# A change to a kernel

A Trainium2 kernel in Tile. Each change is traced through the code before it is run; then its result is given, and at the end why.

## The inputs

From the reference program:

~~~python
D_MODEL = 1024
BATCH = 1
SEQ = 512
DEPTH = 2
GRID_W = 64
CTX_LEN = 256
N_EVEN = (DEPTH + 1) // 2
N_ODD = DEPTH // 2
S5_WIDTH = D_MODEL // 2
S5_GROUP = 16
S5_GROUPS = S5_WIDTH // S5_GROUP
S5_STATE = 64
NA_WIDTH = D_MODEL - S5_WIDTH
NA_HEAD_DIM = 64
NA_HEADS = NA_WIDTH // NA_HEAD_DIM
NA_WIN_R = 8
NA_WIN_C = 16
IN_WIDTH = S5_WIDTH + 3 * NA_WIDTH
MIX_WIDTH = S5_WIDTH + NA_WIDTH
D_FF = 4 * D_MODEL
N_MOD = 6
EPS = 1e-6
NEG_INF = -1e30
kernel_name = 'hybrid_s5_natten_fnet_dit_trunk'
_drawn_inputs = setup_inputs
def setup_inputs(seed: int = 0) -> dict:
    key = jax.random.key(seed)
    ks = jax.random.split(key, 24)
    f32 = jnp.float32
    def nrm(k, shape, std):
        return jax.random.normal(k, shape, f32) * std
    G, P, H = S5_GROUPS, S5_STATE, S5_GROUP
    x = nrm(ks[0], (BATCH, SEQ, D_MODEL), 1.0)
    c = nrm(ks[1], (BATCH, D_MODEL), 1.0)
    ctx = nrm(ks[2], (BATCH, CTX_LEN, D_MODEL), 1.0)
    c_ctx = nrm(ks[3], (D_MODEL,), 1.0)
    w_mod = nrm(ks[4], (DEPTH, D_MODEL, N_MOD * D_MODEL), 0.5 * D_MODEL ** -0.5)
    b_mod = nrm(ks[5], (DEPTH, N_MOD * D_MODEL), 0.02)
    norm_g = 1.0 + nrm(ks[6], (DEPTH, 4, D_MODEL), 0.05)
    w_in = nrm(ks[7], (N_EVEN, D_MODEL, IN_WIDTH), D_MODEL ** -0.5)
    w_out_even = nrm(ks[8], (N_EVEN, MIX_WIDTH, D_MODEL), MIX_WIDTH ** -0.5)
    s5_lam_re = -0.5 + nrm(ks[9], (N_EVEN, 2, G, P), 0.01)
    s5_lam_im = math.pi * jnp.arange(P, dtype=f32) + nrm(ks[10], (N_EVEN, 2, G, P), 0.01)
    s5_log_dt = jax.random.uniform(ks[11], (N_EVEN, 2, G), f32, minval=math.log(1e-3), maxval=math.log(1e-1))
    s5_b_re = nrm(ks[12], (N_EVEN, 2, G, P, H), (2.0 * H) ** -0.5)
    s5_b_im = nrm(ks[13], (N_EVEN, 2, G, P, H), (2.0 * H) ** -0.5)
    s5_c_re = nrm(ks[14], (N_EVEN, 2, G, H, P), (2.0 * P) ** -0.5)
    s5_c_im = nrm(ks[15], (N_EVEN, 2, G, H, P), (2.0 * P) ** -0.5)
    s5_d = nrm(ks[16], (N_EVEN, S5_WIDTH), 1.0)
    s5_w_glu = nrm(ks[17], (N_EVEN, S5_WIDTH, S5_WIDTH), S5_WIDTH ** -0.5)
    na_rpb = nrm(ks[18], (N_EVEN, NA_HEADS, 2 * NA_WIN_R - 1, 2 * NA_WIN_C - 1), 0.1)
    w_fourier = nrm(ks[19], (N_ODD, D_MODEL, D_MODEL), D_MODEL ** -0.5)
    w_ff1 = nrm(ks[20], (DEPTH, D_MODEL, D_FF), D_MODEL ** -0.5)
    w_ff2 = nrm(ks[21], (DEPTH, D_FF, D_MODEL), D_FF ** -0.5)
    return {'x': x, 'c': c, 'ctx': ctx, 'c_ctx': c_ctx, 'w_mod': w_mod, 'b_mod': b_mod, 'norm_g': norm_g,
            'w_in': w_in, 'w_out_even': w_out_even, 's5_lam_re': s5_lam_re, 's5_lam_im': s5_lam_im,
            's5_log_dt': s5_log_dt, 's5_b_re': s5_b_re, 's5_b_im': s5_b_im, 's5_c_re': s5_c_re,
            's5_c_im': s5_c_im, 's5_d': s5_d, 's5_w_glu': s5_w_glu, 'na_rpb': na_rpb,
            'w_fourier': w_fourier, 'w_ff1': w_ff1, 'w_ff2': w_ff2}
def setup_inputs(seed=0):
    import zlib
    import numpy as np
    out = dict(_drawn_inputs(seed))
    spreads = {}
    factors = {'s5_lam_re': 8.0,
     's5_b_re': 3.148,
     's5_b_im': 3.249,
     's5_c_re': 3.163,
     's5_c_im': 3.212,
     'na_rpb': 8.0}
    for name, (base, spread) in spreads.items():
        noise = np.random.default_rng([zlib.crc32(name.encode()), seed]).standard_normal(out[name].shape)
        drawn = base * np.exp(spread * noise) if base else spread * noise
        out[name] = __import__('jax').numpy.asarray(drawn.astype(out[name].dtype))
    for name, factor in factors.items():
        out[name] = (out[name] * factor).astype(out[name].dtype)
    return out
~~~

## The kernel

This version passes the check below. Parts that the changes do not touch are left out, as marked.

~~~python
import math
from contextlib import ExitStack
import concourse.bass as bass
import concourse.tile as tile
from concourse import mybir
F32 = mybir.dt.float32
F32R = mybir.dt.float32r
U32 = mybir.dt.uint32
I32 = mybir.dt.int32
AF = mybir.ActivationFunctionType
ALU = mybir.AluOpType
AX = mybir.AxisListType
PSUM = bass.MemoryType.PSUM
DRAM = bass.MemoryType.DRAM
D = 1024
S = 512
C = 256
FF = 4096
EPS = 1e-6
MULT, ADD, SUB, MAX, MIN = ALU.mult, ALU.add, ALU.subtract, ALU.max, ALU.min
MAGIC = 12582912.0
PI_LO = 3.1415925
TURN = 4294966784.0
# ... lines 24 to 28 left out
class Weights:
    SIZE = 2056
    def __init__(self, nc, raws, pairs):
        self.nc, self.pools = nc, {"wraw": raws, "whi": pairs, "wlo": pairs}
        self.n = {"wraw": 0, "whi": 0, "wlo": 0}
    def _tile(self, dt, tag, n0, n1):
        n = self.n[tag]
        self.n[tag] += 1
        pool = self.pools[tag][n % len(self.pools[tag])]
        t = pool.tile([128, self.SIZE], dt, tag=tag, name=f"{tag}{n}", bufs=self.pools[tag].count(pool))
        return t[:, 0:n0 * n1].rearrange("p (a b) -> p a b", a=n0)
    def raw(self, src, n0, n1):
        t = self._tile(F32, "wraw", n0, n1)
        if src is not None:
            self.nc.sync.dma_start(t, src)
        return t
    def slot(self, n0, n1):
        return self._tile(F32R, "whi", n0, n1), self._tile(F32R, "wlo", n0, n1)
    def split(self, t, n0, n1, pair=None):
        hi, lo = pair or self.slot(n0, n1)
        self.nc.scalar.copy(hi, t)
        self.nc.vector.tensor_tensor(lo, t, hi.bitcast(F32), SUB)
        return hi, lo
    def pair(self, src, n0, n1, pair=None):
        return self.split(self.raw(src, n0, n1), n0, n1, pair)
    def table(self, hi_lo, n0, n1):
        parts = self.slot(n0, n1)
        for t, src in zip(parts, hi_lo):
            self.nc.gpsimd.dma_start(t, src)
        return parts
def interleave(*gens):
    live = list(gens)
    while live:
        for g in list(live):
            for _ in range(g[1]):
                try:
                    next(g[0])
                except StopIteration:
                    live.remove(g)
                    break
def chain(*gens):
    for g in gens:
        yield from g
def trunk(tc, I, out, dump=None):
    nc = tc.nc
    V, A, P, T, SY = nc.vector, nc.scalar, nc.gpsimd, nc.tensor, nc.sync
    es = ExitStack()
    def pool(name, bufs=1, side=None, space=None):
        if space is DRAM:
            return tc.tile_pool(name=name, bufs=bufs, space=space)
        kw = {} if space is None else {"space": space}
        return tc.tile_pool(name=name, bufs=bufs, side=side, reuse_waits="tile", **kw)
    def mm3(ps, lh, ll, rh, rl, start, stop):
        T.matmul(ps, lh, rh, start=start, stop=False)
        T.matmul(ps, lh, rl, start=False, stop=False)
        T.matmul(ps, ll, rh, start=False, stop=stop)
    with es:
# ... lines 86 to 91 left out
        W = Weights(nc, [wp, wp], [wp, wp])
        def ps_mm(nm="mm"):
            return ps.tile([128, 512], F32, tag="mm", name=nm, bufs=6)
        def ps_t(nm="pt"):
            return ps.tile([128, 512], F32, tag="pt", name=nm, bufs=2)
        def big(tag, dt, nm, n=4096):
            return bigp.tile([128, n], dt, tag=tag, name=nm)
        sx = ExitStack()
        s5 = sx.enter_context(pool("s5", side="right"))
        K0 = s5.tile([128, 234], F32, name="K0")
# ... lines 102 to 105 left out
        ident = cst.tile([128, 128], F32, name="ident")
        A.dma_start(ident, I["ident"])
        ones = cst.tile([128, 128], F32, name="ones")
        P.memset(ones, 1.0)
        vec = cst.tile([128, 6, 8], F32, name="vec")
        A.dma_start(vec, I["vec"])
        mhalf = cst.tile([128, 1], F32, name="mhalf")
        P.memset(mhalf, -0.5)
        quart = s5.tile([128, 1], I32, name="quart")
        P.memset(quart, 1 << 30)
        nidx = s5.tile([128, 98], I32, name="nidx")
        cs = cst.tile([128, 8, 2], F32, name="cs")
        csr = s5.tile([128, 8, 4], F32R, name="csr")
        A.activation(cs, cT, AF.Tanh, scale=0.5)
# ... lines 120 to 123 left out
        def rstd(src, junk):
            ss = sml.tile([128, 1], F32, tag="ss", name="ss")
            A.activation(junk, src, AF.Square, accum_out=ss)
            ms = sml.tile([128, 1], F32, tag="ms", name="ms")
            P.tensor_scalar(ms, ss, 1.0 / D, EPS, MULT, ADD)
            r = sml.tile([128, 1], F32, tag="rstd", name="rstd")
            P.tensor_tensor(r, ms, mhalf, ALU.pow)
            return r
        def split_to(hi, lo, src):
            A.copy(hi, src)
            V.tensor_tensor(lo, src, hi.bitcast(F32), SUB)
        def gemv_sum(p, layer, slot, bias):
            acc = p.tile([128, D], F32, tag="gacc", name="gacc", bufs=1)
            if bias:
                P.memset(acc, 0.0)
                SY.dma_start(acc[0:1], I["b_mod"][layer:layer + 1, slot * D:(slot + 1) * D])
            for k2 in range(4):
                w = W.raw(I["w_mod"][layer, k2 * 256:(k2 + 1) * 256, slot * D:(slot + 1) * D]
                          .rearrange("(k p) n -> p k n", p=128), 2, D)
                for j in range(2):
                    cw = cs[:, 2 * k2 + j, 0:1]
                    if bias or k2 or j:
                        V.scalar_tensor_tensor(acc, w[:, j], cw, acc, MULT, ADD)
                    else:
                        V.tensor_scalar(acc, w[:, j], cw, None, MULT)
                yield
            return acc
        def gemv_row(p, layer, slot, dst, norm, plus):
            acc = yield from gemv_sum(p, layer, slot, True)
            SY.dma_start(dst, I["norm_g"][layer, norm:norm + 1].to_broadcast([128, D]))
            for hf in range(2):
                pg = ps_t("grow")
                cols = slice(hf * 512, hf * 512 + 512)
                T.matmul(pg, ones, acc[:, cols], start=True, stop=True)
                if plus:
                    V.scalar_tensor_tensor(dst[:, cols], pg, 1.0, dst[:, cols], ADD, MULT)
                else:
                    V.tensor_tensor(dst[:, cols], pg, dst[:, cols], MULT)
            yield
        def gemv_cols(p, layer, slot, dst, b, g):
            acc = yield from gemv_sum(p, layer, slot, False)
            pg = ps_t("gcol")
            for k in range(8):
                T.matmul(pg[:, 2 * k:2 * k + 2], acc[:, k * 128:k * 128 + 128], ones[:, 0:2], start=True, stop=True)
            if g is None:
                V.tensor_tensor(dst, pg[:, 0:16:2], vec[:, b], ADD)
            else:
                V.scalar_tensor_tensor(dst, pg[:, 0:16:2], 1.0, vec[:, b], ADD, ADD)
                V.tensor_tensor(dst, dst, vec[:, g], MULT)
            yield
# ... lines 174 to 176 left out
        XY = s5.tile([128, 2, 64, 9], F32, name="XY")
        FK = s5.tile([128, 2, 64, 8], F32, name="FK")
        Fi = s5.tile([128, 32], I32, name="Fi")
        lam8 = s5.tile([128, 32], F32, name="lam8")
        dT = s5.tile([16, 32], F32, name="dT")
        def win(i):
            return W.pair(I["w_in"][0, :, i * 256:(i + 1) * 256].rearrange("(k p) n -> p k n", p=128), 8, 256)
        def proj(dst, wh, wl, xh, xl):
            for k in range(8):
                mm3(dst, wh[:, k], wl[:, k], xh[:, k], xl[:, k], k == 0, k == 7)
# ... lines 187 to 190 left out
        def load_mod(k):
            wm = wmp.tile([128, 8, 2, 128], F32, tag="wm", name="wm")
            for s_, slot in enumerate((1, 0)):
                SY.dma_start(wm[:, :, s_], I["w_mod"][0, :, slot * D + k * 128: slot * D + (k + 1) * 128]
                             .rearrange("(k p) n -> p k n", p=128))
            return wm
        wms = {0: load_mod(0)}
        xt = []
        for t in range(6):
            src = I["xP"][t * 128:(t + 1) * 128] if t < 4 else I["ctx"][(t - 4) * 128:(t - 3) * 128]
            x_ = st1.tile([128, D], F32, name=f"xt{t}")
            (A if t % 2 else SY).dma_start(x_, src)
            xt.append(x_)
        wms[1] = load_mod(1)
        def cmul(dre, dim_, src, bre, bim, t1, t2):
            V.tensor_tensor(t1, src, bre, MULT)
            V.tensor_tensor(t2, src, bim, MULT)
            V.tensor_tensor(dre, t1[:, 0], t2[:, 1], SUB)
            V.tensor_tensor(dim_, t1[:, 1], t2[:, 0], ADD)
        with pool("s5t", side="right") as st:
            def small(nm, n=64):
                return st.tile([128, n], F32, name=nm)
            A.dma_start(dT, I["s5d"])
            A.dma_start(nidx, I["nidx"])
            xs, xn, xp = small("xs"), small("xn"), small("xp")
            def exp_small(dst, src):
                V.tensor_scalar(xs, src, 88.0, -87.0, MIN, MAX)
                V.tensor_scalar(xn, xs, 1.0 / math.log(2.0), MAGIC, MULT, ADD)
                V.tensor_scalar(xn, xn, MAGIC, None, SUB)
                V.scalar_tensor_tensor(xs, xn, -LN2A, xs, MULT, ADD)
                V.scalar_tensor_tensor(xs, xn, -LN2B, xs, MULT, ADD)
                V.tensor_scalar(xp, xs, 1.0 / 5040.0, None, MULT)
                for f in (720.0, 120.0, 24.0, 6.0, 2.0, 1.0):
                    V.scalar_tensor_tensor(xp, xp, 1.0 / f, xs, ADD, MULT)
                V.tensor_scalar(xn, xn, 8388608.0 + 127.0, None, ADD)
                V.tensor_scalar(xn.bitcast(U32), xn.bitcast(U32), 23, None, ALU.logical_shift_left)
                V.scalar_tensor_tensor(dst, xp, 1.0, xn, ADD, MULT)
# ... lines 228 to 255 left out
            pw = st.tile([128, 2, 64, 9], F32, name="pw")
# ... lines 257 to 260 left out
            t1 = st.tile([128, 2, 64, 8], F32, name="ct1")
            t2 = st.tile([128, 2, 64, 8], F32, name="ct2")
# ... lines 263 to 284 left out
            fx = st.tile([128, 2, 64], F32, name="fx")
# ... lines 286 to 293 left out
        su = drp.tile([S, 8, 98], F32, name="su")
        kd = drp.tile([8, 16, 4, 240], F32, name="kd")
        Ac = s5.tile([128, 8, 2], F32, name="Ac")
        Bc = s5.tile([128, 8, 2], F32, name="Bc")
        P.tensor_scalar(bm1, bm1, 1.0, 1.0, MULT, ADD)
        wu = [win(0), win(1)]
        for t in range(6):
            j = zp.tile([128, D], mybir.dt.bfloat16, tag="sq", name="sq", bufs=1)
            V.tensor_scalar(xt[t], xt[t], rstd(xt[t], j), None, MULT)
        pul = [ps_mm("pul") for _ in range(4)]
        def mod_cols(k):
            wm = wms.pop(k)
            wmh = wmp.tile([128, 8, 256], F32R, tag="wmh", name="wmh")
            wml = wmp.tile([128, 8, 256], F32R, tag="wml", name="wml")
# ... lines 308 to 316 left out
            gr = zp.tile([4, 256], F32, tag="gr", name="gr")
# ... lines 318 to 322 left out
        def x_cols(k):
            for i, (hi, lo, t0, n) in enumerate(((lh, ll, 0, 4), (ch, cl, 4, 2))):
                pt = ps_t("ptx")[:, 0:n * 128]
                for j in range(n):
                    T.transpose(pt[:, j * 128:j * 128 + 128], xt[t0 + j][:, k * 128:(k + 1) * 128], ident)
                z = zp.tile([128, 512], F32, tag="z", name="z")[:, 0:n * 128]
                A.activation(hi[:, k], pt, AF.Identity, bias=Bc[:, k, i:i + 1], scale=Ac[:, k, i:i + 1])
                A.activation(z, hi[:, k].bitcast(F32), AF.Identity, bias=Bc[:, k, i:i + 1], scale=-1.0)
                V.scalar_tensor_tensor(lo[:, k], pt, Ac[:, k, i:i + 1], z, MULT, ADD)
# ... lines 332 to 345 left out
        gh = gp.tile([128, 4, S], F32, name="gh")
        qT = gp.tile([128, 4, S], F32, name="qT")
        kT = gp.tile([128, 4, S], F32, name="kT")
        kcT = gp.tile([128, 4, C], F32, name="kcT")
        vl = gp.tile([128, 5, 512], F32, name="vl")
        vc = gp.tile([128, 2, 512], F32, name="vc")
        s5b = sx.enter_context(pool("s5b", side="right"))
        for mt in range(4):
            uT = s5b.tile([128, 8, 98], F32, tag=f"t{1 + mt % 2}", name="uT")
# ... lines 355 to 399 left out
        def s5_params(b):
            g0 = b * 4
            BC = s5b.tile([128, 4, 2, 4, 16], F32, tag="BC", name="BC")
            for hf in range(2):
                SY.dma_start(BC[hf * 64:hf * 64 + 64], I["s5bc"][:, b])
            R = s5b.tile([128, 2, 4, 98], I32, tag="R", name="R", bufs=2)
# ... lines 406 to 410 left out
            Q = s5b.tile([128, 2, 4, 16, 8], F32, tag="Q", name="Q")
            CA = s5b.tile([128, 2, 4, 9, 16], F32, tag="CA", name="CA", bufs=2)
            for d in range(2):
                tmp = s5b.tile([128, 576], F32, tag="qt", name="qt")[:, 0:512].rearrange("p (g h s) -> p g h s", g=4, h=16)
# ... lines 415 to 422 left out
            Qt = s5b.tile([128, 4, 2, 2, 64], F32, tag="Qt", name="Qt", bufs=2)
# ... lines 424 to 429 left out
            for d in range(2):
                tmp = s5b.tile([128, 576], F32, tag="qt", name="qt").rearrange("p (g e h) -> p g e h", g=4, e=9)
# ... lines 432 to 439 left out
            for g2 in range(2):
                kp = ps_t("kp")[0:16].rearrange("p (j d e h) -> p j d e h", j=2, d=2, e=8)
                Kh = s5b.tile([16, 2, 15, 16], F32, tag="Kh", name="Kh")
                dd = s5b.tile([16, 2, 16], F32, tag="dd", name="dd")
# ... lines 444 to 455 left out
            M = s5b.tile([128, 4, 128], F32, tag="M", name="M")
# ... lines 457 to 461 left out
        def s5_scan(b):
# ... lines 463 to 465 left out
            U = s5b.tile([128, 4, 98], F32, tag="U", name="U", bufs=2)
            SY.dma_start(U, su[g0 * 16:g0 * 16 + 64].rearrange("(g h) i j -> (h i) g j", g=4))
            dl = s5b.tile([128, 4, 66], F32, tag="dl", name="dl")
            dc = s5b.tile([128, 4, 32], F32, tag="dc", name="dc")
# ... lines 470 to 478 left out
            t1 = s5b.tile([128, 2, 4, 98], F32, tag="t1", name="t1")
            t2 = s5b.tile([128, 2, 4, 98], F32, tag="t2", name="t2")
# ... lines 481 to 484 left out
            zl = s5b.tile([128, 2, 4, 66], F32, tag="zl", name="zl")
            zc = s5b.tile([128, 2, 4, 32], F32, tag="zc", name="zc")
# ... lines 487 to 490 left out
            def scan(z, dec):
                zf, df = z.rearrange("p c g n -> p c (g n)"), dec.rearrange("p g n -> p (g n)")
                for c in range(2):
                    V.tensor_tensor_scan(zf[0:64, c], df[0:64], zf[0:64, c], 0.0, MULT, ADD)
                    V.tensor_tensor_scan(zf[64:128, c, ::-1], df[64:128, ::-1], zf[64:128, c, ::-1], 0.0, MULT, ADD)
# ... lines 496 to 500 left out
            t1 = s5b.tile([128, 2, 4, 66], F32, tag="t1", name="t1")
            t2 = s5b.tile([128, 2, 4, 66], F32, tag="t2", name="t2")
# ... lines 503 to 505 left out
            St = s5b.tile([128, 2, 4, 64], F32, tag="St", name="St")
# ... lines 507 to 516 left out
            if b % 2 == 0:
                s5_scan.y8 = s5b.tile([64, 8, 128], F32, tag="y8", name="y8")
# ... lines 519 to 529 left out
        def s5_gen():
            for b in range(8):
                yield from s5_scan(b)
                if b + 2 < 8:
                    yield from s5_params(b + 2)
# ... lines 535 to 537 left out
        wd = drp.tile([8, 5, 8, 15, 8], F32, name="wd")
# ... lines 539 to 550 left out
        def row(tag, nm):
            return rowp.tile([128, D], F32, tag=tag, name=nm)
        G1 = row("ra", "G1")
        A2, B2, A4, B4 = (rowp.tile([128, 8], F32, name=n) for n in ("A2", "B2", "A4", "B4"))
        mixx = ExitStack()
        mixp = mixx.enter_context(pool("mixp", side="right"))
        mh = mixp.tile([128, 8, S], F32R, name="mh")
        ml = mixp.tile([128, 8, S], F32R, name="ml")
        nab = mx.enter_context(pool("nab"))
        RM = big("acc", F32, "RM")
# ... lines 561 to 570 left out
        bias = []
# ... lines 572 to 579 left out
        def na_gen():
# ... lines 581 to 592 left out
            def scores(i):
# ... lines 594 to 596 left out
                if h == 0:
                    sums[ct] = sml.tile([128, 8], F32, tag="sm", name="sm")
# ... lines 599 to 604 left out
                nm = sml.tile([128, 1], F32, tag="nm", name="nm")
                V.tensor_reduce(nm, sc[:, 0:w], AX.X, MAX, negate=True)
                A.activation(pes[i % 3][:, 0:w], sc[:, 0:w], AF.Exp, bias=nm, accum_out=sums[ct][:, h:h + 1])
            def turn(i):
                pt = ps_t("ptp").rearrange("p (j n) -> p j n", j=4)
                for j, (o, _, _) in enumerate(cts[i // 8][3]):
                    T.transpose(pt[:, j], pes[i % 3][:, o:o + 128], ident)
                A.copy(pTs[i % 2], pt)
            def values(i):
                ct, h = divmod(i, 8)
                if h == 0:
                    outs[ct] = ps_mm("po").rearrange("p (h d) -> p h d", h=8)
                for j, (_, kn, vv) in enumerate(cts[ct][3]):
                    T.matmul(outs[ct][:, h], pTs[i % 2][0:kn, j], vv[:, h * 64:h * 64 + 64], start=(j == 0), stop=(j == 3))
                if h == 7:
                    rs = sml.tile([128, 8], F32, tag="rs", name="rs")
                    V.reciprocal(rs, sums[ct])
                    V.tensor_tensor(ots.rearrange("p (h d) -> p h d", h=8), outs[ct],
                                    rs[:, :, None].to_broadcast([128, 8, 64]), MULT)
            def to_mix(ct):
                pt = ps_t("pto").rearrange("p (j n) -> p j n", j=4)
                for j in range(4):
                    T.transpose(pt[:, j], ots[:, j * 128:j * 128 + 128], ident)
                split_to(mh[:, 4:8, ct * 128:ct * 128 + 128], ml[:, 4:8, ct * 128:ct * 128 + 128], pt)
            for i in range(38):
                if i < 32:
# ... lines 631 to 638 left out
        def glu_gen():
            gHL = big("acc", F32R, "gHL").rearrange("p (c k n) -> p c k n", c=2, k=4)
            gH, gL = gHL[:, 0], gHL[:, 1]
            for k in range(4):
                e1 = nab.tile([128, 512], F32, tag="e1", name="e1")
# ... lines 644 to 647 left out
                V.tensor_tensor(e1, e1, y, MULT)
                A.activation(e2, e1, AF.Tanh, scale=math.sqrt(2.0 / math.pi))
                V.scalar_tensor_tensor(y, e2, 1.0, y, ADD, MULT)
                A.activation(y, y, AF.Copy, scale=0.25)
                split_to(gH[:, k], gL[:, k], y)
                yield
            wh, wl = W.pair(I["w_glu"].rearrange("(k p) n -> p k n", p=128), 4, 512)
            yield
            for m in range(4):
# ... lines 657 to 660 left out
                tz = nab.tile([128, 512], F32, tag="e1", name="tz")
                A.activation(tz, pz, AF.Tanh)
                V.scalar_tensor_tensor(tz, tz, 1.0, gh[:, m], ADD, MULT)
                split_to(mh[:, m], ml[:, m], tz)
                yield
        def wout(i, pair=None):
            hf, kk = divmod(i, 2)
            return W.pair(I["w_out"][kk * 512:kk * 512 + 512, hf * 512:hf * 512 + 512]
                          .rearrange("(k p) n -> p k n", p=128), 4, 512, pair)
        wo = {}
        def side_gen():
            yield from gemv_row(nab, 0, 2, G1, 1, False)
            yield from gemv_cols(nab, 0, 4, A2, 0, 4)
            yield from gemv_cols(nab, 0, 3, B2, 1, None)
            for i in range(3):
                wo[i] = wout(i)
                yield
# ... lines 678 to 683 left out
        h = hp.tile([128, 4, D], F32, name="h")
        wkp = es.enter_context(pool("wkp"))
        def wide(nm):
            return wkp.tile([128, D], F32, tag="rt", name=nm, bufs=3)
        def residual(t, src, G):
            tm = wide("tm")
            V.scalar_tensor_tensor(tm, src, rstd(src, tm), G, MULT, MULT)
            V.tensor_tensor(h[:, t], h[:, t], tm, ADD)
        def normed(t):
            m = wide("m")
            V.tensor_scalar(m, h[:, t], rstd(h[:, t], m), None, MULT)
            return m
        def halves(t):
            return t.rearrange("p (c n) -> p c n", c=2)[:, :, 0:2048].rearrange("p c (k n) -> p c k n", k=8)
        def to_cols(i, ns, Ac, Bc, hi, lo):
            for k0 in range(0, 8, 2):
                pt = ps_t("ptn").rearrange("p (j n) -> p j n", j=2)
                for j in range(2):
                    k = k0 + j
                    for t in range(2):
                        T.transpose(pt[:, j, t * 128:t * 128 + 128], ns[2 * i + t][:, k * 128:(k + 1) * 128], ident)
                for j in range(2):
                    k = k0 + j
                    z = wkp.tile([128, 512], F32, tag="z", name="z", bufs=2)[:, 0:256]
                    A.activation(hi[:, i, k], pt[:, j], AF.Identity, bias=Bc[:, k:k + 1], scale=Ac[:, k:k + 1])
                    A.activation(z, hi[:, i, k].bitcast(F32), AF.Identity, bias=Bc[:, k:k + 1], scale=-1.0)
                    V.scalar_tensor_tensor(lo[:, i, k], pt[:, j], Ac[:, k:k + 1], z, MULT, ADD)
        def acc_tile(name):
            return big("acc", F32, name).rearrange("p (t d) -> p t d", t=4)
        acts = None
        def act_tile(nm):
            return acts.tile([128, 514], F32R, tag="ah", name=nm + "h", bufs=6), \
                acts.tile([128, 514], F32R, tag="al", name=nm + "l", bufs=6)
        def small_tile(dt, nm):
            return acts.tile([128, 512], dt, tag="rl", name=nm, bufs=2)
        def load1(layer, c):
            return W.pair(I["w_ff1"][layer, :, c * 256:(c + 1) * 256].rearrange("(k p) n -> p k n", p=128), 8, 256)
        def load2(layer, p_, hf):
            return W.pair(I["w_ff2"][layer, p_ * 512:(p_ + 1) * 512, hf * 512:(hf + 1) * 512]
                          .rearrange("(k p) n -> p k n", p=128), 4, 512)
        om = acc_tile("om")
        f0 = [big(t, F32R, "f0" + t, 4104) for t in ("fh", "fl")]
        wox = ExitStack()
        woe = wox.enter_context(pool("woe"))
        wo[3] = wout(3, [woe.tile([128, 4, 512], F32R, name=n) for n in ("woh", "wol")])
        def wout_mm(t, hf):
            pt = ps_mm("po")
            for k in range(8):
                wh, wl = wo[2 * hf + k // 4]
                tk = slice(t * 128, t * 128 + 128)
                mm3(pt, mh[:, k, tk], ml[:, k, tk], wh[:, k % 4], wl[:, k % 4], k == 0, k == 7)
            A.copy(om[:, t, hf * 512:hf * 512 + 512], pt)
        fh, fl = halves(f0[0]), halves(f0[1])
        ns = {}
        w1 = {}
        for t in range(4):
            SY.dma_start(h[:, t], I["xP"][t * 128:(t + 1) * 128])
        for t, hf in ((0, 0), (1, 0), (0, 1), (1, 1), (2, 0), (2, 1), (3, 0), (3, 1)):
            wout_mm(t, hf)
            if hf:
                residual(t, om[:, t], G1)
                ns[t] = normed(t)
                if t == 1:
                    to_cols(0, ns, A2, B2, fh, fl)
            if (t, hf) == (3, 0):
                w1[0] = load1(0, 0)
# ... lines 750 to 753 left out
        A1r = rw.tile([128, D], F32, name="A1r")
        G2 = rw.tile([128, D], F32, tag="rb", name="G2")
        G3 = row("ra", "G3")
        if dump:
            dump("h0a", h)
        def mlp(layer, fh, fl, w1, G, late, extra, done, tail):
            acc = acc_tile("facc")
            act = {}
            def ff1(f, half=None):
                c = f // 2
                if c not in w1:
                    w1[c] = load1(layer, c)
                wh, wl = w1[c]
                c0 = (f % 2) * 128
                n0, n1 = (0, S) if half is None else (half * 256, half * 256 + 256)
                hv_ = slice(0, 2) if half is None else slice(half, half + 1)
                pf = ps_mm("pf")[:, 0:n1 - n0]
                po = pf.rearrange("p (c n) -> p c n", n=256)
                for k in range(8):
                    mm3(po, wh[:, k, c0:c0 + 128], wl[:, k, c0:c0 + 128], fh[:, hv_, k], fl[:, hv_, k], k == 0, k == 7)
                if f not in act:
                    act[f] = act_tile("a")
                ah, al = act[f]
                rl = small_tile(F32, "rl")[:, 0:n1 - n0]
                A.activation(rl, pf, AF.Relu)
                A.activation(ah[:, n0:n1], rl, AF.Square)
                V.tensor_tensor(rl, rl, rl, MULT)
                V.tensor_tensor(al[:, n0:n1], rl, ah[:, n0:n1].bitcast(F32), SUB)
            def ff2(p_):
                ws = [load2(layer, p_, hf) for hf in range(2)]
                order = [(hf, t) for hf in range(2) for t in range(4)]
                if p_ == 7:
                    tail()
                    order = [(hf, t) for t in range(4) for hf in range(2)]
                for hf, t in order:
                    pt = ps_t("pff") if p_ == 7 and t else ps_mm("pff")
                    for j in range(4):
                        ah, al = act[p_ * 4 + j]
                        tk = slice(t * 128, t * 128 + 128)
                        mm3(pt, ah[:, tk], al[:, tk], ws[hf][0][:, j], ws[hf][1][:, j], j == 0, j == 3)
                    dst = acc[:, t, hf * 512:hf * 512 + 512]
                    if p_ == 0:
                        A.copy(dst, pt)
                    else:
                        V.tensor_tensor(dst, dst, pt, ADD)
                    if p_ == 7 and hf == 1:
                        residual(t, acc[:, t], G)
                        done(t)
            for f in range(4):
                ff1(f, 0)
                if f == 1:
                    late()
            for f in range(4):
                ff1(f, 1)
            for p_ in range(8):
                if p_ < 7:
                    ff1(4 * p_ + 4)
                ff2(p_)
                for _ in range(5):
                    next(extra, None)
                if p_ < 7:
                    for f in range(3):
                        ff1(4 * p_ + 5 + f)
            for _ in extra:
                pass
        hd = drp.tile([S, D], F32, name="hd")
        hr = drp.tile([255, D], F32, name="hr")
        hv = hd.rearrange("(r c i) d -> c r i d", c=8, i=8)
        alt = rw.tile([1, 258], F32R, name="alt")
        zero = rw.tile([1, 512], F32R, name="zero")
        x256 = rw.tile([128, 2, 4], F32R, name="x256")
        Bq = rw.tile([128, 5], F32, name="Bq")
        fo = {}
        def tables():
            al = wkp.tile([128, 512], F32, tag="z", name="al", bufs=2)[0:1, 0:258]
            SY.dma_start(al, I["alt"])
            A.copy(alt, al)
            zf = wkp.tile([128, 512], F32, tag="z", name="zf", bufs=2)[0:1]
            P.memset(zf, 0.0)
            A.copy(zero, zf)
            fo["S"] = W.table([I["tabS"][c].rearrange("(k p) n -> p k n", p=128) for c in range(2)], 4, 514)
            fo["f"] = [big(t, F32R, "f1" + t, 4104) for t in ("fh", "fl")]
        def fold_cols(q, E, m):
            V.tensor_tensor(E[:, 1:512], m[:, 1:512], m[:, 1023:512:-1], ADD)
            for i, op in enumerate((ADD, SUB)):
                V.tensor_tensor(q[:, i, 1:256], E[:, 1:256], E[:, 511:256:-1], op)
                V.tensor_tensor(q[:, i, 0:1], m[:, 0:1], m[:, 512:513], op)
        def gemv_fold(p):
            acc = yield from gemv_sum(p, 1, 0, True)
            q, E = wide("qb").rearrange("p (c n) -> p c n", c=4), wide("Eb")
            fold_cols(q, E, acc)
            pg = ps_t("gfold")
            for e in range(4):
                T.matmul(pg[:, 2 * e:2 * e + 2], q[:, e // 2, (e % 2) * 128:(e % 2) * 128 + 128], ones[:, 0:2],
                         start=True, stop=True)
            A.activation(Bq[:, 0:4], pg[:, 0:8:2], AF.Copy, scale=math.sqrt(512.0))
            T.matmul(pg[0:1, 8:10], E[:, 256:257], ones[:, 0:2], start=True, stop=True)
            A.activation(Bq[0:1, 4:5], pg[0:1, 8:9], AF.Copy, scale=math.sqrt(512.0))
            yield
        def fold(t):
            for b in range(2):
                SY.dma_start(hv[2 * t + b], h[b * 64:b * 64 + 64, t])
            m = wide("m")
            V.scalar_tensor_tensor(m, h[:, t], rstd(h[:, t], m), A1r, MULT, MULT)
            eo = wide("eo").rearrange("p (c n) -> p c n", c=2)
            q = wide("q4").rearrange("p (i n) -> p i n", i=4)
            fold_cols(q, eo[:, 0], m)
            V.tensor_tensor(eo[:, 1, 1:512], m[:, 1:512], m[:, 1023:512:-1], SUB)
            for i, op in enumerate((ADD, SUB)):
                V.tensor_tensor(q[:, 2 + i, 1:256], eo[:, 1, 1:256], eo[:, 1, 511:256:-1], op)
            A.copy(q[:, 2, 0:1], eo[:, 1, 256:257])
            P.memset(q[:, 3, 0:1], 0.0)
            split_to(x256[:, 0, t:t + 1], x256[:, 1, t:t + 1], eo[:, 0, 256:257])
            cw = slice(t * 1024, t * 1024 + 1024)
            split_to(fo["f"][0][:, cw], fo["f"][1][:, cw], q.rearrange("p i n -> p (i n)"))
        def stage1(t):
            Th, Tl = fo["S"]
            if t == 0:
                fo["P"] = [ps_mm("pst") for _ in range(5)]
                for p_ in fo["P"]:
                    T.matmul(p_, zero[:, 0:128], zero, start=True, stop=False)
            ps4, nq = fo["P"][0:4], fo["P"][4]
            def tr(dst, l, c0, c1):
                T.matmul(dst, l[0], Th[:, t, c0:c1], start=False, stop=False)
                T.matmul(dst, l[0], Tl[:, t, c0:c1], start=False, stop=False)
                T.matmul(dst, l[1], Th[:, t, c0:c1], start=False, stop=False)
            for e in range(8):
                l = [f[:, t * 1024 + e * 128:t * 1024 + e * 128 + 128] for f in fo["f"]]
                tr(ps4[e // 2][:, (e % 2) * 256:(e % 2) * 256 + 256], l, *((2, 258) if e < 4 else (258, 514)))
                if e < 4:
                    tr(nq[:, 264 + 2 * e:266 + 2 * e], l, 0, 2)
            tr(nq[0:1, 0:258], [x256[:, c, t:t + 1] for c in range(2)], 0, 258)
            if t == 3:
                for p_ in fo["P"]:
                    T.matmul(p_, zero[:, 0:128], zero, start=False, stop=True)
        def done0(t):
            if t:
                stage1(t - 1)
            fold(t)
        mlp(0, fh, fl, w1, G2, lambda: to_cols(1, ns, A2, B2, fh, fl), chain(
            gemv_row(rw, 0, 5, G2, 3, False), gemv_row(rw, 1, 1, A1r, 0, True), gemv_fold(rw),
            gemv_row(rw, 1, 2, G3, 1, False), gemv_cols(rw, 1, 4, A4, 2, 5), gemv_cols(rw, 1, 3, B4, 3, None)),
            done0, tables)
        if dump:
            dump("h0b", h)
        SY.dma_start(hr.rearrange("t (o d) -> o t d", o=2), hd[257:512].rearrange("t (o d) -> o t d", o=2)[:, ::-1])
        stage1(3)
        WF = I["w_fourier"]
        wq = {}
        def stack3(src, o, hs, ls):
            n = src.shape[1]
            f = wkp.tile([128, 512], F32, tag="z", name="s3", bufs=2)
            P.memset(f[0:65], 0.0)
            rh = small_tile(F32R, "rh")[0:1, 0:n]
            A.copy(rh, src)
            for r in hs:
                A.copy(f[r:r + 1, 0:n], rh.bitcast(F32))
            for r in ls:
                V.tensor_tensor(f[r:r + 1, 0:n], src, rh.bitcast(F32), SUB)
            A.copy(o, f[0:65, 0:n])
        def mapw(q, pair=None):
# ... lines 915 to 922 left out
            P.memset(wv[0:1, 0], 0.0)
            hi, lo = pair or W.slot(8, 256)
            ws = wide("ws").rearrange("p (k n) -> p k n", k=4)
            V.tensor_tensor(ws, wr, wv, ADD)
            split_to(hi[:, 0:4], lo[:, 0:4], ws)
            V.tensor_tensor(wr, wr, wv, SUB)
            P.memset(wr[0:1, 0], 0.0)
            split_to(hi[:, 4:8], lo[:, 4:8], wr)
            w5 = small_tile(F32, "w5")[0:1, 0:256]
            SY.dma_start(w5, WF[512:513, cols])
            wn = rw.tile([65, 256], F32R, tag="wn", name="wn", bufs=4)
            stack3(w5, wn, (0, 64), (32,))
            wq[q] = hi, lo, wn
        fo["D"] = W.table([I["tabD"][c].rearrange("(k p) n -> p k n", p=128) for c in range(2)], 2, 1026)
        mapw(0)
        ps4, nq = fo["P"][0:4], fo["P"][4]
        PE_ = [f[:, 0:1032].rearrange("p (e n) -> p e n", e=4) for f in fo["f"]]
        PS_ = [f[:, 1032:2056].rearrange("p (e n) -> p e n", e=4) for f in fo["f"]]
        for i in range(2):
            pe = ps4[i].rearrange("p (e n) -> p e n", e=2)
            V.tensor_tensor(pe[:, :, 0], pe[:, :, 0], Bq[:, 2 * i:2 * i + 2], ADD)
            split_to(PE_[0][:, 2 * i:2 * i + 2, 2:258], PE_[1][:, 2 * i:2 * i + 2, 2:258], pe)
        split_to(PE_[0][:, :, 0:2], PE_[1][:, :, 0:2], nq[:, 264:272].rearrange("p (e n) -> p e n", e=4))
        V.tensor_tensor(nq[0:1, 2:3], nq[0:1, 2:3], Bq[0:1, 4:5], ADD)
        p2 = [a[0:1, 0:258] for a in act_tile("p2")]
        split_to(p2[0], p2[1], nq[0:1, 0:258])
        for i in range(2):
            split_to(PS_[0][:, 2 * i:2 * i + 2], PS_[1][:, 2 * i:2 * i + 2],
                     ps4[2 + i].rearrange("p (e n) -> p e n", e=2))
        mapw(1, [f[:, 2056:4104].rearrange("p (k n) -> p k n", k=8) for f in fo["f"]])
        Th, Tl = fo["D"]
        def feat(dst, X, e0, c0, n, row):
            for k in range(2):
                mm3(dst, Th[:, k, c0:c0 + n], Tl[:, k, c0:c0 + n], X[0][:, e0 + k], X[1][:, e0 + k],
                    k == 0, k == 1 and not row)
            if row:
                T.matmul(dst, alt[:, c0:c0 + n], p2[0], start=False, stop=False)
                T.matmul(dst, alt[:, c0:c0 + n], p2[1], start=False, stop=True)
        AB = []
        for m_ in range(4):
            ah, al = act_tile("ab")
            even, c = m_ < 2, (m_ % 2) * 128
            pa = ps_mm("pa")[:, 0:258]
            feat(pa, PE_, 0 if even else 2, c if even else 258 + c, 128, even)
            split_to(ah[:, 0:258], al[:, 0:258], pa)
            pa = ps_mm("pa")[:, 0:256]
            feat(pa, PS_, 2 if even else 0, (770 if even else 514) + c, 128, False)
            split_to(ah[:, 258:514], al[:, 258:514], pa)
            AB.append((ah, al))
        pn = ps_mm("pn")[0:1, 0:258]
        feat(pn, PE_, 0, 256, 1, True)
        ny = rw.tile([65, 258], F32R, name="ny")
# ... lines 975 to 981 left out
        SY.dma_start(h[:, 3], hr[127:255])
        oa = acc_tile("oa")
        def stage3(q, j):
            hi, lo, wn = wq[q]
            cols = slice(q * 256, q * 256 + 256)
            ka = slice(2 + j * 128, 130 + j * 128)
            kb = slice(258 + j * 128, 386 + j * 128)
            def cospart(dst, ks):
                for m_ in range(4):
                    mm3(dst, AB[m_][0][:, ks], AB[m_][1][:, ks], hi[:, m_], lo[:, m_], m_ == 0, False)
                T.matmul(dst, ny[:, ks], wn, start=False, stop=True)
            pq = ps_mm("pq")
            for m_ in range(4):
                mm3(pq[:, 0:256], AB[m_][0][:, kb], AB[m_][1][:, kb], hi[:, 4 + m_], lo[:, 4 + m_], m_ == 0, m_ == 3)
            qs = wkp.tile([128, 512], F32, tag="z", name="qs", bufs=2)[:, 0:256]
            A.copy(qs, pq[:, 0:256])
            pp = ps_mm("pp")
            cospart(pp[:, 0:256], ka)
            V.scalar_tensor_tensor(oa[:, 2 * j, cols], qs, -1.0, pp[:, 0:256], MULT, ADD)
            V.tensor_tensor(oa[:, 2 * j + 1, cols], qs, pp[:, 0:256], ADD)
            if j == 0:
                p2 = ps_mm("p2")[0:2, 0:256]
                cospart(p2, slice(0, 2))
                A.copy(oa[0:1, 1, cols], p2[0:1])
        fh, fl = halves(fo["f"][0]), halves(fo["f"][1])
        ns, w1 = {}, {}
        for q in range(4):
            stage3(q, 0)
        for q in range(4):
            stage3(q, 1)
            if q == 0:
                w1[0] = load1(1, 0)
            if q < 2:
                residual(q, oa[:, q], G3)
                ns[q] = normed(q)
            if q == 1:
                to_cols(0, ns, A4, B4, fh, fl)
        for t in range(2, 4):
            residual(t, oa[:, t], G3)
            ns[t] = normed(t)
        if dump:
            dump("h1a", h)
        def put(t):
            SY.dma_start(out[t * 128:t * 128 + 128], h[:, t])
        G4 = rw.tile([128, D], F32, tag="rb", name="G4")
        mlp(1, fh, fl, w1, G4, lambda: to_cols(1, ns, A4, B4, fh, fl), gemv_row(rw, 1, 5, G4, 3, False), put, lambda: None)
def prepare(i):
    import numpy as np
# ... lines 1030 to 1043 left out
    k0[:, 40:104] = np.tile(i["s5_lam_re"][0].reshape(64, 64).T, (2, 1))
    k0[:, 104:168] = np.tile(i["s5_lam_im"][0].reshape(64, 64).T, (2, 1))
    k0[:, 168:232] = i["s5_log_dt"][0].reshape(1, 64)
    k0[0:4, 232:234] = np.tile(np.eye(2), (2, 1))
# ... lines 1048 to 1062 left out
    mk = np.zeros((128, 3, 256), np.float32)
    for v, ct in enumerate((0, 1, 3)):
        q, k = cq.reshape(-1, 1) + 16 * ct, ck.reshape(1, -1) + 16 * ct
        c0 = np.clip(q - 8, 0, 48)
# ... lines 1067 to 1071 left out
    def two_parts(t):
        t = t.astype(np.float32)
        m, e = np.frexp(t)
        hi = np.ldexp(np.rint(m * 4096.0) / 4096.0, e).astype(np.float32)
        return np.stack([hi, t - hi])
    def angle(p, q, n):
        return 2 * np.pi * ((p[:, None] * q[None]) % n) / n
# ... lines 1079 to 1100 left out
def kernel(**inputs):
# ... lines 1102 to 1106 left out
    aps = {k: nc.dram_tensor(k, v.shape, mybir.dt.from_np(v.dtype), kind="ExternalInput").ap()
           for k, v in arrays.items()}
    out = nc.dram_tensor("out", (S, D), F32, kind="ExternalOutput").ap()
# ... lines 1110 to 1121 left out
~~~

## The check

Each version is built for the chip and then run in the instruction-level simulator with its race detector on. The run must end, and the outputs must be finite and agree with the reference within bounds. A version can fail by a data race, a semaphore race, a deadlock, NaN or inf, wrong values, a read of memory that it has not written, or a refusal by the build. The simulator fills memory that was never written with NaN and refuses most reads of bytes that still belong to an earlier tile. Tile gives a tile its slot at its first write; tiles of one tag take their slots in the order in which the code first writes them, while other ready work may be reordered; a deadlock over slots is found when the kernel is built.

## Change 1, to the kernel above

~~~diff
--- before.py
+++ after.py
@@ -686,9 +686,9 @@
         def wide(nm):
             return wkp.tile([128, D], F32, tag="rt", name=nm, bufs=3)
         def residual(t, src, G):
-            tm = wide("tm")
-            V.scalar_tensor_tensor(tm, src, rstd(src, tm), G, MULT, MULT)
-            V.tensor_tensor(h[:, t], h[:, t], tm, ADD)
+            junk = wkp.tile([128, 512], F32, tag="z", name="sq", bufs=2).bitcast(mybir.dt.bfloat16)
+            V.scalar_tensor_tensor(src, src, rstd(src, junk), G, MULT, MULT)
+            V.tensor_tensor(h[:, t], h[:, t], src, ADD)
         def normed(t):
             m = wide("m")
             V.tensor_scalar(m, h[:, t], rstd(h[:, t], m), None, MULT)
@@ -704,10 +704,15 @@
                         T.transpose(pt[:, j, t * 128:t * 128 + 128], ns[2 * i + t][:, k * 128:(k + 1) * 128], ident)
                 for j in range(2):
                     k = k0 + j
+                    a, b = Ac[:, k:k + 1], Bc[:, k:k + 1]
                     z = wkp.tile([128, 512], F32, tag="z", name="z", bufs=2)[:, 0:256]
-                    A.activation(hi[:, i, k], pt[:, j], AF.Identity, bias=Bc[:, k:k + 1], scale=Ac[:, k:k + 1])
-                    A.activation(z, hi[:, i, k].bitcast(F32), AF.Identity, bias=Bc[:, k:k + 1], scale=-1.0)
-                    V.scalar_tensor_tensor(lo[:, i, k], pt[:, j], Ac[:, k:k + 1], z, MULT, ADD)
+                    if j:
+                        V.tensor_scalar(z, pt[:, j], a, b, MULT, ADD)
+                        split_to(hi[:, i, k], lo[:, i, k], z)
+                    else:
+                        A.activation(hi[:, i, k], pt[:, j], AF.Identity, bias=b, scale=a)
+                        A.activation(z, hi[:, i, k].bitcast(F32), AF.Identity, bias=b, scale=-1.0)
+                        V.scalar_tensor_tensor(lo[:, i, k], pt[:, j], a, z, MULT, ADD)
         def acc_tile(name):
             return big("acc", F32, name).rearrange("p (t d) -> p t d", t=4)
         acts = None
@@ -833,18 +838,20 @@
             A.copy(zero, zf)
             fo["S"] = W.table([I["tabS"][c].rearrange("(k p) n -> p k n", p=128) for c in range(2)], 4, 514)
             fo["f"] = [big(t, F32R, "f1" + t, 4104) for t in ("fh", "fl")]
-        def fold_cols(q, E, m):
+        def fold_cols(E, m):
             V.tensor_tensor(E[:, 1:512], m[:, 1:512], m[:, 1023:512:-1], ADD)
-            for i, op in enumerate((ADD, SUB)):
-                V.tensor_tensor(q[:, i, 1:256], E[:, 1:256], E[:, 511:256:-1], op)
-                V.tensor_tensor(q[:, i, 0:1], m[:, 0:1], m[:, 512:513], op)
+        def fold_again(E, m):
+            for i, op in ((1, SUB), (0, ADD)):
+                V.tensor_tensor(m[:, i * 256 + 1:i * 256 + 256], E[:, 1:256], E[:, 511:256:-1], op)
+                V.tensor_tensor(m[:, i * 256:i * 256 + 1], m[:, 0:1], m[:, 512:513], op)
         def gemv_fold(p):
             acc = yield from gemv_sum(p, 1, 0, True)
-            q, E = wide("qb").rearrange("p (c n) -> p c n", c=4), wide("Eb")
-            fold_cols(q, E, acc)
+            E = wide("Eb")
+            fold_cols(E, acc)
+            fold_again(E, acc)
             pg = ps_t("gfold")
             for e in range(4):
-                T.matmul(pg[:, 2 * e:2 * e + 2], q[:, e // 2, (e % 2) * 128:(e % 2) * 128 + 128], ones[:, 0:2],
+                T.matmul(pg[:, 2 * e:2 * e + 2], acc[:, e * 128:e * 128 + 128], ones[:, 0:2],
                          start=True, stop=True)
             A.activation(Bq[:, 0:4], pg[:, 0:8:2], AF.Copy, scale=math.sqrt(512.0))
             T.matmul(pg[0:1, 8:10], E[:, 256:257], ones[:, 0:2], start=True, stop=True)
@@ -856,16 +863,16 @@
             m = wide("m")
             V.scalar_tensor_tensor(m, h[:, t], rstd(h[:, t], m), A1r, MULT, MULT)
             eo = wide("eo").rearrange("p (c n) -> p c n", c=2)
-            q = wide("q4").rearrange("p (i n) -> p i n", i=4)
-            fold_cols(q, eo[:, 0], m)
+            fold_cols(eo[:, 0], m)
             V.tensor_tensor(eo[:, 1, 1:512], m[:, 1:512], m[:, 1023:512:-1], SUB)
-            for i, op in enumerate((ADD, SUB)):
-                V.tensor_tensor(q[:, 2 + i, 1:256], eo[:, 1, 1:256], eo[:, 1, 511:256:-1], op)
-            A.copy(q[:, 2, 0:1], eo[:, 1, 256:257])
-            P.memset(q[:, 3, 0:1], 0.0)
+            fold_again(eo[:, 0], m)
+            for i, op in ((2, ADD), (3, SUB)):
+                V.tensor_tensor(m[:, i * 256 + 1:i * 256 + 256], eo[:, 1, 1:256], eo[:, 1, 511:256:-1], op)
+            A.copy(m[:, 512:513], eo[:, 1, 256:257])
+            P.memset(m[:, 768:769], 0.0)
             split_to(x256[:, 0, t:t + 1], x256[:, 1, t:t + 1], eo[:, 0, 256:257])
             cw = slice(t * 1024, t * 1024 + 1024)
-            split_to(fo["f"][0][:, cw], fo["f"][1][:, cw], q.rearrange("p i n -> p (i n)"))
+            split_to(fo["f"][0][:, cw], fo["f"][1][:, cw], m)
         def stage1(t):
             Th, Tl = fo["S"]
             if t == 0:
@@ -887,16 +894,19 @@
                 for p_ in fo["P"]:
                     T.matmul(p_, zero[:, 0:128], zero, start=False, stop=True)
         def done0(t):
+            if t > 1:
+                stage1(t - 2)
             if t:
-                stage1(t - 1)
-            fold(t)
+                fold(t - 1)
         mlp(0, fh, fl, w1, G2, lambda: to_cols(1, ns, A2, B2, fh, fl), chain(
             gemv_row(rw, 0, 5, G2, 3, False), gemv_row(rw, 1, 1, A1r, 0, True), gemv_fold(rw),
             gemv_row(rw, 1, 2, G3, 1, False), gemv_cols(rw, 1, 4, A4, 2, 5), gemv_cols(rw, 1, 3, B4, 3, None)),
             done0, tables)
         if dump:
             dump("h0b", h)
+        fold(3)
         SY.dma_start(hr.rearrange("t (o d) -> o t d", o=2), hd[257:512].rearrange("t (o d) -> o t d", o=2)[:, ::-1])
+        stage1(2)
         stage1(3)
         WF = I["w_fourier"]
         wq = {}
@@ -1013,11 +1023,12 @@
                 w1[0] = load1(1, 0)
             if q < 2:
                 residual(q, oa[:, q], G3)
-                ns[q] = normed(q)
-            if q == 1:
-                to_cols(0, ns, A4, B4, fh, fl)
+            else:
+                ns[q - 2] = normed(q - 2)
+        residual(2, oa[:, 2], G3)
+        to_cols(0, ns, A4, B4, fh, fl)
+        residual(3, oa[:, 3], G3)
         for t in range(2, 4):
-            residual(t, oa[:, t], G3)
             ns[t] = normed(t)
         if dump:
             dump("h1a", h)
~~~

### Trace

1. The hunks, in order.
 - `residual`: no `wide` tile; junk is a tag "z" tile viewed as bf16; `src` is scaled in place and added to `h`.
 - `to_cols`: odd `j` goes through `V.tensor_scalar` into z, then `split_to`.
 - `fold_cols` is split, and the new `fold_again` writes its quarters over `m`.
 - `gemv_fold`: the matmuls read `acc`, not `q`.
 - `fold`: `m` takes the four quarters; `q4` is gone.
 - `done0` and the lines after `mlp`: fold and stage1 each run one trip later; `fold(3)` and `stage1(2)` come after.
 - Layer 1 tail: `normed(0)`, `normed(1)` run at q=2, 3; `to_cols(0)` runs after `residual(2)`.

2. `residual` junk: `[128, 512]` F32 is 2048 bytes a partition, which is 1024 bf16 elements, the width of `src` (`om[:, t]`, `acc[:, t]`, `oa[:, t]`, each D = 1024). The printed code bitcasts only between equal sizes, so the widened last dimension rests on the usual meaning of the call; any other number of elements a partition would be a build refusal. A bf16 junk with an F32 `accum_out` is already in use: `j = zp.tile([128, D], mybir.dt.bfloat16...)` passed to `rstd`. The sum goes to `ss`, F32. The destination is SBUF, so the rule on narrow PSUM writes does not apply.

3. Is `src` read again after it is overwritten? `rstd(src, junk)` is evaluated before the scaling is issued, so Square reads the old values, and Tile orders the Vector write behind that Scalar read. The scaling has output equal to input, element for element, with `G` the second tensor; the Trainium skill's page on VectorE limits its overlap warning to partial overlap in 2-port modes, and a two-tensor op has none. `om[:, t]` is complete at hf = 1 and has no later reader. In `ff2`, `acc[:, t]` gets its last add at p_ = 7, hf = 1. `oa` is taken in step 9.

4. Tag "z", two slots: in layer 0 at t = 1 the order is the junk of `residual(0)`, the junk of `residual(1)`, then eight z tiles in `to_cols(0)`. Each junk has one access, the Square; each z is finished by its own `lo` or `split_to`. No z tile's release depends on a later z tile. `al` and `zf` of `tables` come before the p_ = 7 residuals and are drained by `A.copy`. The chain always advances.

5. `to_cols`, j = 1: `V.tensor_scalar(z, pt[:, j], a, b, MULT, ADD)` has one PSUM tensor input and two F32 `[128, 1]` scalars, sharing a dtype as required. z is `[128, 256]`, as are `pt[:, 1]` and `hi[:, i, k]`. `split_to` writes hi by Scalar, then lo = z - hi. That is the affine result split in two parts, with fp32 rounding at z; harmless. Scalar and Vector may now want the same ptn bank for j = 0 and j = 1: same PSUM tile, and Tile serializes two engines on a bank within a tensor. Closed.

6. `fold_again` by hand. E[1:512] is formed first from m[1:512] and m[1023:512:-1]. Trip i = 1: m[257:512] = E[1:256] - E[511:256:-1], and m[256] = m[0] - m[512]. Neither m[0] nor m[512] has changed. Trip i = 0: m[1:256] = the sum, and m[0] = m[0] + m[512], in place on one element. With ADD first m[0] would have been lost; the written order `((1, SUB), (0, ADD))` keeps it. E is a separate tile, so the reversed reads meet no overwritten bytes.

7. `fold`: `eo[:, 1, 1:512]` reads m before `fold_again`. After it, i = 2 writes m[513:768] and i = 3 writes m[769:1024] from `eo[:, 1]`; m[512] takes eo[1, 256] after `fold_again` has read the old one, and m[768] is zeroed. The four pieces of 256 match the old `q` flattened, and all 1024 columns are written before `split_to(..., m)`. `x256` reads `eo[:, 0, 256]`, untouched. In `gemv_fold`, e = 0, 1 read acc[0:256] and e = 2, 3 read acc[256:512], the old `q[:, e // 2]` layout; e = 2 starts at 256, the SUB quarter. `E[:, 256:257]` is written by `fold_cols`. `gacc` has one slot, and the next generator's write waits for the matmuls.

8. `done0`: t = 0 nothing; t = 1 `fold(0)`; t = 2 `stage1(0)`, `fold(1)`; t = 3 `stage1(1)`, `fold(2)`; then `fold(3)`, `stage1(2)`, `stage1(3)`. Every stage1(t) follows fold(t), and `zero` opens the banks in stage1(0) and closes them in stage1(3). Does PSUM run short? The five "pst" banks now open at t = 2; from t = 1 on `pff` uses `ps_t`, so only the two mm tiles of t = 0 precede them, and those are drained by the `tensor_tensor` adds. Six slots suffice. `A1r` and `Bq`: six generators of five yields each are exhausted by p_ = 5 with five steps a trip, before `done0` first acts. The table "S" needs a W slot beside the two `load2` pairs; the W pools for this phase may be set in lines left out, but the last reader is still `stage1(3)`, so the change adds no demand. `hd`: `fold(3)` issues the last `hv` writes before the `hr` DMA in the code, so that read depends on all eight. Later, `SY.dma_start(h[:, 3], hr[127:255])` overwrites h[:, 3] after fold(3)'s readers, which Tile tracks.

9. Layer 1 tail: `stage3(q, 0)` for all q writes oa[:, 0] and oa[:, 1], row 0 included, before the q = 0 residual. `stage3(q, 1)` writes only oa[:, 2], oa[:, 3], complete at q = 3, before `residual(2)`. `normed(0)` at q = 2 follows `residual(0)`; `ns[q - 2]` gives 0 and 1. `to_cols(0)` reads both and writes columns 0:2048 of `fo["f"]`, whose PE_/PS_ contents were consumed by `feat`. `wq[1]` sits at 2056:4104, touched only by `to_cols(1)`, which is later still.

10. Tag "rt", three slots. Layer 0: ns0, ns1, ns2, then ns3 takes ns0's slot, freed by `to_cols(0)`, which precedes it. Then "Eb" takes ns1's. `fold` takes m and eo, two instead of three, both freed inside the trip. Layer 1 tail: ns0, ns1, ns2, and ns3 after `to_cols(0)`. The users in `mapw`, partly left out, are unchanged. No cycle forms.

11. Weighing: no fault was found. The riskiest new access is the in-place fold over `m`, closed by `for i, op in ((1, SUB), (0, ADD))` and by `eo[:, 1, 1:512]` being formed before `fold_again`. What remains is the size-changing bitcast in `residual`, the smaller risk of a refusal. The forecast is that the version passes.

Verdict before the run: it passes the check (chance of passing: 88 in 100).

### Result

The version passed the check.

## Why change 1 passed

A near version produced NaN or inf:

~~~text
NonfiniteError: hd_3963 has 65536 nan elements, 25.098039215686274%
~~~

From that version to this one:

~~~diff
--- before.py
+++ after.py
@@ -905,6 +905,6 @@
         if dump:
             dump("h0b", h)
+        fold(3)
         SY.dma_start(hr.rearrange("t (o d) -> o t d", o=2), hd[257:512].rearrange("t (o d) -> o t d", o=2)[:, ::-1])
-        fold(3)
         stage1(2)
         stage1(3)
~~~

The easiest place to break was the move of the last fold past the end of `mlp`. `done0` now runs `fold(t - 1)`, so its four calls cover folds 0 to 2, and the added `fold(3)` must stand before the DMA that fills `hr` from `hd[257:512]`. It does.

The near version had that DMA first. `hv = hd.rearrange("(r c i) d -> c r i d", c=8, i=8)` gives each `hv[c]` 64 rows, and `fold(3)` writes `hv[6]` and `hv[7]`. In rows 257 to 511 these own 2 × 4 × 8 = 64 rows, which is 64 × 1024 = 65536 elements. The read takes 255 × 1024 = 261120, and 65536 / 261120 is 25.098%, exactly the message. Tile derives a dependency from accesses in code order, so a write traced after the read cannot feed it.

The rule comes from the language's tracking of accesses together with the check's NaN fill; the message confirms it. In the passing order the read depends on all eight `hv` writes.

The in-place fold is the other risk. `for i, op in ((1, SUB), (0, ADD))` uses `m[:, 0:1]` for the difference before overwriting it, and `eo[:, 1, 1:512]` is formed before `fold_again`.

On a chip. No chip run of this version is shown, and a pass in the simulator leaves that open.

The trace in hindsight. The forecast was right. Step 8 decided it: it placed the last `hv` writes before the `hr` DMA and drew the dependency on all eight, the very order the near version breaks. The final step, however, named the in-place fold as the riskiest access; steps 6 and 7 close that correctly. Step 2 rested on "the usual meaning" of a size-changing bitcast, which the result settles for the build and the simulator. Step 8's slot for table "S" rested partly on left-out lines, and step 10 on the partly left-out `mapw`; the pass shows that no slot deadlock was found there.

To carry over. When a pipelined stage is delayed by one trip, check that its drained last call stands in the code before every reader of what it writes, DRAM tiles included, by mapping the written rows onto the rows read.
